# A change to a kernel

A Trainium2 kernel in raw Bass. Each change is traced through the code before it is run; then its result is given, and at the end why.

## The inputs

From the reference program:

~~~python
D_MODEL = 1024
BATCH = 1
SEQ = 2048
DEPTH = 1
CTX_LEN = 256
GRID_W = 64
D_MIX = D_MODEL
CHUNK = 128
EPS = 1e-6
RET_HEADS = 4
RET_WIDTH = D_MIX // 2
RET_DK = RET_WIDTH // RET_HEADS
RET_DV = RET_WIDTH // RET_HEADS
ROPE_BASE = 10000.0
SSD_WIDTH = D_MIX - RET_WIDTH
SSD_HEADDIM = 64
SSD_HEADS = SSD_WIDTH // SSD_HEADDIM
SSD_GROUPS = 2
SSD_HPG = SSD_HEADS // SSD_GROUPS
SSD_STATE = 128
SSD_CONV = 5
SSD_CONV_CH = SSD_WIDTH + 2 * SSD_GROUPS * SSD_STATE
D_PROJ = 4 * RET_WIDTH + SSD_WIDTH + SSD_CONV_CH + 2 * SSD_HEADS
MOE_GROUPS = 4
EXPERTS_PER_GROUP = 8
N_EXPERTS = MOE_GROUPS * EXPERTS_PER_GROUP
TOP_K = 2
D_EXPERT = D_MODEL // 2
MOE_BLOCK = 128
kernel_name = "hybrid_retention_ssd_hmoe_prefix_dit"
~~~

The reference program's inputs, by name, type and shape:

~~~text
x: float32 [1, 2048, 1024]
c: float32 [1, 1024]
ctx: float32 [1, 256, 1024]
c_ctx: float32 [1024]
w_mod: float32 [1, 1024, 6144]
b_mod: float32 [1, 6144]
norm_pre_mix: float32 [1, 1024]
norm_post_mix: float32 [1, 1024]
norm_pre_ffn: float32 [1, 1024]
norm_post_ffn: float32 [1, 1024]
w_in: float32 [1, 1024, 3600]
w_out: float32 [1, 1024, 1024]
ret_decay_f: float32 [1, 4]
ret_decay_b: float32 [1, 4]
ret_gn_w: float32 [1, 512]
ssd_conv_w: float32 [1, 5, 1024]
ssd_conv_b: float32 [1, 1024]
ssd_dt_bias_f: float32 [1, 8]
ssd_dt_bias_b: float32 [1, 8]
ssd_a_log_f: float32 [1, 8]
ssd_a_log_b: float32 [1, 8]
ssd_d: float32 [1, 8]
ssd_norm_w: float32 [1, 512]
moe_w_rg: float32 [1, 1024, 4]
moe_b_rg: float32 [1, 4]
moe_w_re: float32 [1, 4, 1024, 8]
moe_b_re: float32 [1, 4, 8]
moe_w_gate: float32 [1, 32, 1024, 512]
moe_w_up: float32 [1, 32, 1024, 512]
moe_w_down: float32 [1, 32, 512, 1024]
~~~

## The kernel

This version passes the check below. Parts that the changes do not touch are left out, as marked.

~~~python
import math
from contextlib import ExitStack
import numpy as np
import concourse.bass as bass
from concourse import mybir
F32 = mybir.dt.float32
I32 = mybir.dt.int32
F32R = mybir.dt.float32r
U32 = mybir.dt.uint32
ALU = mybir.AluOpType
ACT = mybir.ActivationFunctionType
AX = mybir.AxisListType.X
P = 128
# ... lines 14 to 19 left out
NL = SEQ // P
# ... lines 21 to 41 left out
    def __init__(self, sem, per=1, credit=0):
        self.sem, self.per, self.credit = sem, per, credit
    def at(self, turn, n=None):
        return turn * self.per + (self.credit + (self.per if n is None else n))
# ... lines 46 to 48 left out
    def sem(self, slot):
        return self.sems[slot]
    def at(self, use):
        return use * (16 * self.dmas) + (16 * self.dmas + self.credit)
# ... lines 53 to 55 left out
def one_after_the_other(nc, *parts):
    with nc.Block() as block:
        @block.sync
        def _(sp):
# ... lines 60 to 62 left out
        def _(pool):
# ... lines 64 to 66 left out
        def _(pe):
# ... lines 68 to 70 left out
        def _(act):
# ... lines 72 to 74 left out
        def _(dve):
# ... lines 76 to 85 left out
    def counter(self, name, per=1, credit=0):
        return Counter(self.semaphore(name), per, credit)
    def landing(self, name, slots=1, dmas=1, credit=0):
        return Landing([self.semaphore(f"{name}{s}") for s in range(slots)], dmas, credit)
# ... lines 90 to 95 left out
    def at(self, name, shape, offset, dt=F32):
        return self.nc.alloc_sbuf_tensor_at(name, shape, dt, offset=offset)
# ... lines 98 to 110 left out
def pairs(eng, first, last):
    with eng.Fori(0, (last - first) // 2) as i:
# ... lines 113 to 149 left out
def tile_of(dram, t, lo=None, hi=None):
# ... lines 151 to 157 left out
def front(nc, kit, io, g, dram):
# ... lines 159 to 181 left out
    LAST = {c: n + 1 for n, (c, _) in enumerate(PIECES)}
    def is_ctx(p, t):
        return t == 0
    def made(p, t):
        return [o for o, (c, _) in enumerate(OUTS[p]) if not (is_ctx(p, t) and c in ("q", "g", "z"))]
# ... lines 187 to 197 left out
    with ExitStack() as st:
# ... lines 199 to 220 left out
        wm = [kit.at(f"w_mod{i}", [P, KD, 512], at) for i, at in enumerate((hh_at, hl_at, g["w_low_at"], g["w_high_at"]))]
        w_first = kit.at("w_first", [P, RING, 2, 512], under)
        place = kit.places(rope_at)
        both = place("c_both", [P, KD, P])
# ... lines 225 to 326 left out
        def pieces_of(chunk):
            return [n for n, (c, _) in enumerate(PIECES) if c == chunk]
# ... lines 329 to 331 left out
        def _(sp):
# ... lines 333 to 442 left out
            for n, d in enumerate("fb"):
# ... lines 444 to 504 left out
        def _(pool):
# ... lines 506 to 520 left out
        def _(act):
# ... lines 522 to 681 left out
        def _(pe):
# ... lines 683 to 702 left out
            def products(p, s, o):
# ... lines 704 to 709 left out
                if c[:2] == "ch":
                    for b in range(2):
                        w = slice((2 * j + b) * P, (2 * j + b + 1) * P)
                        for k in range(KD):
                            for n, (a, h) in enumerate(((wh, hh), (wh, hl), (wl, hh))):
                                m = nc.tensor.matmul(bank[:, b * 2 * P:(b + 1) * 2 * P], a[:, PLACE[c], k, w], h[:, s, k], start=(k == 0 and n == 0), stop=(k == KD - 1 and n == 2))
                    return m
                if c == "dt":
                    for k in range(KD):
                        for n, h in enumerate((hh, hl)):
# ... lines 720 to 722 left out
                for k in range(KD):
                    for n, (h, high_) in enumerate(((hh, True), (hh, False), (hl, True))):
# ... lines 725 to 768 left out
            for t in range(NGR):
                if t:
                    pe.wait_ge(hTl.sem, hTl.at(t))
                for o, (c, j) in enumerate(OUTS[0]):
# ... lines 773 to 786 left out
            def dt_sums():
                pe.wait_ge(small_in.sem(0), small_in.at(0))
                pe.wait_ge(dstep.sem, 15)
                for d, tris in enumerate(((0, 1, 4), (2, 3, 4))):
                    for n, tri in enumerate(tris):
# ... lines 792 to 815 left out
        def _(dve):
# ... lines 817 to 979 left out
            def steps_and_decays():
# ... lines 981 to 1006 left out
                for h in range(RH):
                    last = V.scalar_tensor_tensor(out=g["DT"][:, h], in0=rel[:, 0], scalar=lg[:, 0, h:h + 1], in1=g["DT"][:, h], op0=ALU.mult, op1=ALU.add)
                step(last)
# ... lines 1010 to 1015 left out
            def taps(t, b):
                for k in range(1, CONV):
                    for i, c in enumerate((2 * b, 2 * b + 1)):
# ... lines 1019 to 1048 left out
def states(nc, kit, io, g, dram):
    TURNS = NT + NCT
    with ExitStack() as st:
# ... lines 1052 to 1083 left out
        def _(sp):
# ... lines 1085 to 1094 left out
        def _(pool):
            pool.sem_inc(kds.sem, kds.credit)
# ... lines 1097 to 1109 left out
        def _(pe):
            pe.sem_inc(turned.sem, turned.credit)
            pe.sem_inc(ups.sem, ups.credit)
# ... lines 1113 to 1133 left out
        def _(act):
            act.sem_inc(bts.sem, bts.credit)
# ... lines 1136 to 1146 left out
        def _(dve):
            dve.sem_inc(xws.sem, xws.credit)
            dve.sem_inc(news.sem, news.credit)
# ... lines 1150 to 1166 left out
def mixing(nc, kit, io, g, dram, st):
# ... lines 1168 to 1193 left out
    bank = kit.ps("m_bank", [P, 8, 512], st)
# ... lines 1195 to 1199 left out
    y_out = kit.landing("m_y_out", 2, credit=16)
# ... lines 1201 to 1204 left out
    kds = kit.counter("m_k_decayed", 1, credit=1)
    xws = kit.counter("m_x_weighted", 1, credit=1)
    prod = kit.counter("m_products", 3, credit=3)
    exps = kit.counter("m_decays_exp", 1, credit=1)
    sTs = kit.counter("m_scores_decayed", 1, credit=1)
    spreads = kit.counter("m_steps_spread", 1)
    gate = kit.counter("m_decays_gated", 2, credit=2)
    yret = kit.counter("m_y_ret", 1, credit=1)
    yssd = kit.counter("m_y_ssd", 2, credit=2)
    upr = kit.counter("m_ret_update_ready", 1, credit=1)
    ups = kit.counter("m_ssd_update_ready", 1, credit=1)
    dec = kit.counter("m_state_decayed", 2, credit=2)
    news = kit.counter("m_state_ready", 2, credit=2)
    nms = kit.counter("m_minus_mean_ready")
    stats = kit.counter("m_head_stats", 2)
    rstd = kit.counter("m_rstd", 2)
    eps_added = kit.counter("m_eps_added", 2)
    yrs = kit.counter("m_ret_normed", 2, credit=2)
    ysum = kit.counter("m_ssd_summed", 4, credit=4)
    ssq = kit.counter("m_ssd_ssq", 1, credit=1)
    ssd_gated = kit.counter("m_ssd_gated", 1, credit=1)
    ret_gated = kit.counter("m_ret_gated", 1, credit=1)
    yssdn = kit.counter("m_ssd_normed", 1, credit=1)
    w_out_in = kit.landing("w_out_in", dmas=KD)
    mod_in = kit.landing("m_mod_in")
    first_in = kit.landing("r_first_rows_in", dmas=4)
    g["mixed"], g["mixed_out"], g["mod_in"], g["mixed_sum"] = yssdn, y_out, mod_in, ysum
    wn_whole = kit.counter("m_w_out_gain_ready")
    g["w_scaled"] = w_scaled = kit.counter("m_w_out_scaled", KD)
    zero = kit.sb("m_zero", [P, D // 2], stack=st)
    zeroed = kit.counter("m_zeroed")
    ys_init = kit.landing("rows_summed_init", dmas=NL + 1)
    def turns(eng, body):
        body(-1, -1, 1)
        with eng.Fori(0, NL // 2 - 1) as i:
            for s in range(2):
                body(i * 2 + s, i, s)
        for s in range(2):
            body(NL - 2 + s, NL // 2 - 1, s)
    def there(t):
        return not isinstance(t, int) or 0 <= t < NL
    def by(v, n):
        return v.rearrange("p (h e) -> p h e", h=n)
    def sync(sp):
        for s in range(2):
            sp.sem_inc(y_out.sem(s), y_out.credit)
        def load(t, use, s, tile):
            sp.wait_ge(turned.sem, turned.at(t - 2, 2))
            sp.wait_ge(kds.sem, kds.at(t - 2))
            issue_qk(s, tile)
            sp.wait_ge(yssd.sem, yssd.at(t - 2))
            issue_u(s, tile)
            sp.wait_ge(upr.sem, upr.at(t - 2))
# ... lines 1258 to 1273 left out
        sp.dma_start(g["mod"][:].rearrange("p a b -> p (a b)"), dram["mod"].to_broadcast([P, 4 * D])).then_inc(mod_in.sem(0), 16)
# ... lines 1275 to 1277 left out
        def clear(n):
            rows = dram["ys"][n * P:(n + 1) * P, :].rearrange("p (h d) -> p h d", h=2)
# ... lines 1280 to 1286 left out
        sp.wait_ge(mod_in.sem(0), mod_in.at(0))
        for s in range(2):
            sp.dma_start(g["r_x"][:, s], tile_of(io["x"].rearrange("o (t p) d -> (o t) p d", p=P), s)).then_inc(first_in.sem(0), 16)
            sp.wait_ge(y_out.sem(s), y_out.at(0))
            sp.dma_start(g["r_y"][:, s], tile_of(dram["y"], s + NCT)).then_inc(first_in.sem(0), 16)
        sp.wait_ge(first_in.sem(0), first_in.at(0))
    def gpsimd(pool):
        nc.gpsimd.memset(zero[:], 0.0).then_inc(zeroed.sem, 1)
        for x in (davs, kds, dec, ssd_gated, ret_gated):
            pool.sem_inc(x.sem, x.credit)
# ... lines 1297 to 1300 left out
        def body(t, use, s):
# ... lines 1302 to 1311 left out
            if there(t):
                pool.wait_ge(yrs.sem, yrs.at(t, 2))
                pool.wait_ge(y_out.sem(s), y_out.at(use - 1))
                pool.wait_ge(tok_in.sem(s), tok_in.at(use))
                nc.gpsimd.tensor_tensor(yc[:, s, 0:512], yr[:], tok[:, s, 512:1024], ALU.mult).then_inc(ret_gated.sem, 1)
                pool.wait_ge(ysum.sem, ysum.at(t, 4))
                pool.wait_ge(yssdn.sem, yssdn.at(t - 1))
# ... lines 1319 to 1326 left out
    def tensor(pe):
        for x in (turned, prod, yret, yssd, upr, ups):
            pe.sem_inc(x.sem, x.credit)
# ... lines 1330 to 1339 left out
        def body(t, use, s):
            n, nuse = 1 - s, use + s
            if there(t):
# ... lines 1343 to 1347 left out
                pe.wait_ge(yrs.sem, yrs.at(t - 1))
# ... lines 1349 to 1363 left out
            if there(t):
# ... lines 1365 to 1375 left out
                pe.wait_ge(ysum.sem, ysum.at(t - 1))
# ... lines 1377 to 1382 left out
            if there(t + 1):
# ... lines 1384 to 1395 left out
                pe.wait_ge(ysum.sem, ysum.at(t, 2))
# ... lines 1397 to 1401 left out
    def scalar(act):
        for x in (left, exps, ssq, yrs, yssdn):
            act.sem_inc(x.sem, x.credit)
# ... lines 1405 to 1411 left out
        def last(t):
# ... lines 1413 to 1418 left out
        def body(t, use, s):
            if last(t):
# ... lines 1421 to 1428 left out
            if there(t):
                act.wait_ge(nms.sem, nms.at(t))
                act.wait_ge(ret_gated.sem, ret_gated.at(t - 1))
                for h in range(RH):
                    m = nc.scalar.activation(yr[:, h * P:(h + 1) * P], bank[:, 0, h * P:(h + 1) * P], ACT.Identity, bias=nm[:, h:h + 1], scale=rs[:, h:h + 1])
                    if h % 2:
                        m.then_inc(yrs.sem, 1)
            if there(t + 1):
                act.wait_ge(turned.sem, turned.at(t + 1, 3))
                act.wait_ge(yssd.sem, yssd.at(t))
                nc.scalar.activation(xs[:], bank[:, 2], ACT.Copy).then_inc(left.sem, 1)
                act.wait_ge(turned.sem, turned.at(t + 1, 4))
                act.wait_ge(ups.sem, ups.at(t))
                nc.scalar.activation(bt[:], bank[:, 3, 0:SG * P], ACT.Copy).then_inc(left.sem, 1)
            if there(t):
                act.wait_ge(ssd_gated.sem, ssd_gated.at(t))
                nc.scalar.activation(sq[:], t1[:], ACT.Square, accum_out=rs[:, 4:5]).then_inc(ssq.sem, 1)
            if there(t + 1):
                act.wait_ge(prod.sem, prod.at(t + 1))
                nc.scalar.activation(L[:].rearrange("p h n -> p (h n)"), bank[:, 5:7].rearrange("p a b -> p (a b)"), ACT.Exp).then_inc(exps.sem, 1)
            if there(t):
                act.wait_ge(rstd.sem, rstd.at(t, 2))
                act.wait_ge(y_out.sem(s), y_out.at(use - 1))
                nc.scalar.activation(yc[:, s, 512:D], t1[:], ACT.Copy, scale=rs[:, 5:6]).then_inc(yssdn.sem, 1)
                act.wait_ge(ret_gated.sem, ret_gated.at(t))
                act.wait_ge(yssdn.sem, yssdn.at(t))
                act.dma_start(tile_of(dram["y"], t + NCT), yc[:, s]).then_inc(y_out.sem(s), 16)
# ... lines 1456 to 1463 stand in the diff
        nc.vector.tensor_scalar(g["wn"][:, 4:KD], g["wn"][:, 4:KD], 512.0 ** 0.5, None, ALU.mult).then_inc(wn_whole.sem, 1)
        dve.wait_ge(wn_whole.sem, wn_whole.at(0))
        for c in range(4):
            nc.vector.tensor_scalar(skip[:, c], g["ident"][:, :], g["dcol"][:, c:c + 1], None, ALU.mult).then_inc(skips.sem, 1)
        def body(t, use, s):
            if there(t):
                tile = t + NCT
                dve.wait_ge(spreads.sem, spreads.at(t))
                dve.wait_ge(prod.sem, prod.at(t, 2))
                nc.vector.tensor_tensor(G[:].rearrange("p (c r) n -> p c r n", c=SG), G[:].rearrange("p (c r) n -> p c r n", c=SG),
                                        bank[:, 7, 0:SG * P].rearrange("p (c n) -> p c n", c=SG).unsqueeze(2).to_broadcast([P, SG, SH // SG, P]), ALU.mult).then_inc(gate.sem, 1)
                dve.wait_ge(exps.sem, exps.at(t))
                dve.wait_ge(gate.sem, gate.at(t, 1))
                nc.vector.tensor_tensor(L[:], L[:], G[:], ALU.mult).then_inc(gate.sem, 1)
                dve.wait_ge(yret.sem, yret.at(t))
                for h in range(RH):
                    m = nc.vector.bn_stats(bn[:, h], bank[:, 0, h * P:(h + 1) * P])
                m.then_inc(stats.sem, 1)
                dve.wait_ge(stats.sem, stats.at(t, 1))
                dve.wait_ge(upr.sem, upr.at(t))
                dve.wait_ge(dec.sem, dec.at(t))
                nc.vector.tensor_tensor(g["sf"][:, 1 - s, 0], sd[:, 0], bank[:, 4], ALU.add).then_inc(news.sem, 1)
                for h in range(RH):
# ... lines 1487 to 1493 left out
            if there(t):
                dve.wait_ge(rstd.sem, rstd.at(t, 1))
                dve.wait_ge(yrs.sem, yrs.at(t - 1))
# ... lines 1497 to 1499 left out
                nc.vector.tensor_tensor(by(t3[:], SH), by(bank[:, 5], SH), heads(tile_row(g["E"], tile, 0), SP_), ALU.mult).then_inc(ysum.sem, 1)
                nc.vector.tensor_tensor(by(t2[:], SH), by(bank[:, 6], SH), heads(tile_row(g["E"], tile, 3), SP_), ALU.mult).then_inc(ysum.sem, 1)
                dve.wait_ge(ups.sem, ups.at(t))
                nc.vector.tensor_tensor(g["sf"][:, 1 - s, 1], sd[:, 1], bank[:, 7], ALU.add).then_inc(news.sem, 1)
                dve.wait_ge(ysum.sem, ysum.at(t, 2))
                nc.vector.tensor_tensor(t3[:], t3[:], t2[:], ALU.add).then_inc(ysum.sem, 1)
                dve.wait_ge(yssd.sem, yssd.at(t, 2))
                dve.wait_ge(ysum.sem, ysum.at(t, 3))
                nc.vector.tensor_tensor(t3[:], t3[:], bank[:, 1], ALU.add).then_inc(ysum.sem, 1)
# ... lines 1509 to 1517 left out
def residual(nc, kit, io, g, dram, st):
# ... lines 1519 to 1538 left out
    pT = kit.ps("r_pT", [P, KD, P], st)
    py = kit.ps("r_py", [P, 2, 2, 512], st)
# ... lines 1541 to 1561 left out
    both = kit.sb("o_both", [P, 2, NE], stack=st)
# ... lines 1563 to 1567 left out
    dn = kit.sb("o_dn", [P, 1], stack=st)
    wr2 = kit.sb("o_wr2", [P, 2, NE], stack=st)
    sl = kit.sb("o_sl", [P, 2], stack=st)
    nf = kit.sb("o_counts", [1, NE], stack=st)
    nb = kit.sb("o_nb", [1, NE], I32, stack=st)
    o_in = kit.landing("o_const_in", dmas=2)
    spare_in = kit.landing("o_spare_in")
    ruled = kit.counter("o_const_ready", 10)
    ids_init = kit.landing("o_ids_init", dmas=5)
    ids_out = kit.landing("o_ids_out", dmas=2)
    zeroed = kit.counter("o_zeroed", 5)
    cleared = kit.counter("o_first_rows_cleared")
    spared = kit.counter("o_spare_rows_set")
    step = kit.counter("o_step")
    chosen = kit.counter("o_chosen")
    ranks_read = kit.counter("o_ranks_read")
    placed = kit.counter("o_placed")
    asked = kit.counter("o_exp_done", 2)
    ranked = kit.counter("o_ranked")
    counted = kit.counter("o_counted")
    w_l = kit.landing("r_w_in", dmas=NG + 3)
    y_in = kit.landing("r_y_in", 2)
    x_in = kit.landing("r_x_in", 2)
    x1_out = kit.landing("r_x1_out", 2, credit=16)
# ... lines 1592 to 1597 stand in the diff
    yTh = kit.counter("r_yT_high_ready")
    yTl = kit.counter("r_yT_low_ready")
    prod = kit.counter("r_product")
    ssq_y = kit.counter("r_ssq_y")
    ssq_x = kit.counter("r_ssq_x1")
    eps_y = kit.counter("r_eps_added_y")
    eps_x = kit.counter("r_eps_added_x1")
    rstd_y = kit.counter("r_rstd_y")
    rstd_x = kit.counter("r_rstd_x1")
    yns = kit.counter("r_y_normed")
    x1s = kit.counter("r_x1_ready")
    h2m = kit.counter("r_h2_scaled")
    h2s = kit.counter("r_h2_ready")
    hTt = kit.counter("r_h_transposed", credit=1)
    hTs = kit.counter("r_hT_ready")
    lgp = kit.counter("r_logits_product", credit=1)
    lgs = kit.counter("r_logits_ready", 2, credit=2)
    def turns(eng, body):
        for t in range(-1, NL + 1):
            body(t, t // 2, t % 2)
# ... lines 1618 to 1626 stand in the diff
        def load_y(t, use, s):
            sp.dma_start(y[:, s], tile_of(dram["y"], t + NCT)).then_inc(y_in.sem(s), 16)
        def load_x(t, use, s):
            sp.dma_start(x[:, s], tile_of(io["x"].rearrange("o (t p) d -> (o t) p d", p=P), t)).then_inc(x_in.sem(s), 16)
# ... lines 1631 to 1636 stand in the diff
        one = w_l.sem(0)
        sp.dma_start(wr[:, :, 0:NG], io["moe_w_rg"].rearrange("o (k p) n -> p (o k) n", p=P)).then_inc(one, 16)
        for n in range(NG):
            sp.dma_start(wr[:, :, NG + n * EPG:NG + (n + 1) * EPG], io["moe_w_re"][0, n].rearrange("(k p) e -> p k e", p=P)).then_inc(one, 16)
        sp.dma_start(br[:, 0:NG], io["moe_b_rg"].to_broadcast([P, NG])).then_inc(one, 16)
        sp.dma_start(br[:, NG:NG + NE], io["moe_b_re"].rearrange("o g e -> o (g e)").to_broadcast([P, NE])).then_inc(one, 16)
        for t in range(2, NL):
            sp.wait_ge(yTt.sem, yTt.at(t - 2))
            load_y(t, t // 2, t % 2)
            sp.wait_ge(x1s.sem, x1s.at(t - 2))
            load_x(t, t // 2, t % 2)
            if 3 <= t < 9:
                if t == 3:
                    sp.wait_ge(wls.sem, wls.at(KD - 1))
                third, n = divmod(t - 3, 2)
                load_sixth(sp, io, g["e_raw"], 0, third, n, g["e_w_in"].sem(third))
    def gpsimd(pool):
        pool.wait_ge(g["mixed"].sem, g["mixed"].at(NL - 1))
        nc.gpsimd.memset(none[:, :, 0], SKIP).then_inc(zeroed.sem, 1)
        nc.gpsimd.memset(none[:, :, 2], 0).then_inc(zeroed.sem, 1)
        for s in range(2):
            nc.gpsimd.memset(l8[:, s], -3.0e38).then_inc(zeroed.sem, 1)
        nc.gpsimd.memset(summed[:, 0], 0.0).then_inc(zeroed.sem, 1)
        pool.wait_ge(zeroed.sem, zeroed.at(0))
# ... lines 1661 to 1672 left out
        nc.gpsimd.tensor_scalar(g["spare"][:], row[:, 0:1], SEQ, None, ALU.add).then_inc(ruled.sem, 1)
        for k in range(2):
            nc.gpsimd.tensor_scalar(token[:, :, k, 0], row[:], 0, None, ALU.add).then_inc(ruled.sem, 1)
            nc.gpsimd.tensor_scalar(token[:, :, k, 1], row[:], 0, None, ALU.add).then_inc(ruled.sem, 1)
        def scatter(r):
            if r == 0:
                pool.wait_ge(ids_init.sem(0), ids_init.at(0))
                pool.wait_ge(ruled.sem, ruled.at(0))
            pool.wait_ge(placed.sem, placed.at(r))
            for k in range(2):
                pool.indirect_dma_start(dram["ids"], bass.IndirectOffsetOnAxis(ap=g["slots"][:, k, r:r + 1], axis=0), token[:, r, k], None).then_inc(ids_out.sem(0), 16)
        def body(t, use, s):
            if there(t - 1):
                pool.wait_ge(ssq_x.sem, ssq_x.at(t - 1))
                rstd_root(nc, g, pool, eps_x, t - 1, 1, ss[:, 3:4], ss[:, 1:2], D).then_inc(rstd_x.sem, 1)
            if there(t - 4) and t < NL:
                scatter(t - 4)
            if there(t):
                pool.wait_ge(ssq_y.sem, ssq_y.at(t))
                rstd_root(nc, g, pool, eps_y, t, 1, ss[:, 2:3], ss[:, 0:1], D).then_inc(rstd_y.sem, 1)
            if t == NL - 1:
                scatter(NL - 4)
            if t == NL:
# ... lines 1696 to 1701 stand in the diff
        for s in range(2):
            pool.wait_ge(h2_out.sem(s), h2_out.at(NL // 2 - 1))
        pool.wait_ge(g["e_ids_in"].sem(0), g["e_ids_in"].at(0))
        pool.indirect_dma_start(g["e_x"][:], None, dram["h2"], bass.IndirectOffsetOnAxis(ap=g["e_ids"][:, 0:1], axis=0), bounds_check=SEQ - 1, oob_is_err=False).then_inc(g["e_x_in"].sem(0), 16)
    def tensor(pe):
        pe.wait_ge(g["mixed_sum"].sem, g["mixed_sum"].at(NL - 1))
        pe.wait_ge(g["mod_in"].sem(0), g["mod_in"].at(0))
        for x_ in (hTt, lgp):
            pe.sem_inc(x_.sem, x_.credit)
        ident = g["ident"][:, :]
        def products(t, s):
            if there(t - 2):
                pe.wait_ge(yns.sem, yns.at(t - 2))
            pe.wait_ge(yTh.sem, yTh.at(t))
            pe.wait_ge(yTl.sem, yTl.at(t))
            for k in range(KD):
                if t == NL - 1 and k == KD - 2:
                    ranks(t - 3)
                pe.wait_ge(wls.sem, wls.at(k))
                for part, with_ in ((0, wh), (0, wl), (1, wh)):
                    for n in range(2):
                        m = nc.tensor.matmul(py[:, s, n], yT[:, s, part, k], with_[:, k, n * 512:(n + 1) * 512], start=(k == 0 and part == 0 and with_ is wh),
                                             stop=(k == KD - 1 and part == 1))
            m.then_inc(prod.sem, 1)
        def logits(r):
            pe.wait_ge(w_l.sem(0), w_l.at(0))
            pe.wait_ge(hTs.sem, hTs.at(r))
            pe.wait_ge(lgs.sem, lgs.at(r - 1))
            for k in range(KD):
                m = nc.tensor.matmul(pl[:, 0:NG + NE], hT[:, r % 2, k], wr[:, k], start=(k == 0), stop=(k == KD - 1))
            m.then_inc(lgp.sem, 1)
        def ranks(r):
            pe.wait_ge(chosen.sem, chosen.at(r))
            if r:
                pe.wait_ge(ranks_read.sem, ranks_read.at(r - 1))
            else:
                pe.wait_ge(zeroed.sem, zeroed.at(0))
                pe.wait_ge(ruled.sem, ruled.at(0))
            nc.tensor.matmul(pr[:, 0:NE], g["tri"][:, 3], both[:, r % 2], start=True, stop=False)
            nc.tensor.matmul(pr[:, 0:NE], g["tri"][:, 4], summed[:, r % 3], start=False, stop=True).then_inc(ranked.sem, 1)
            if r == NL - 1:
                nc.tensor.matmul(pr[:, NE:2 * NE], g["tri"][:, 4], both[:, r % 2], start=True, stop=False)
                nc.tensor.matmul(pr[:, NE:2 * NE], g["tri"][:, 4], summed[:, r % 3], start=False, stop=True).then_inc(counted.sem, 1)
        def keep_busy(n):
            pe.wait_ge(yns.sem, yns.at(NL - 2))
            for _ in range(n):
                nc.tensor.matmul(py[:, NL % 2, 0], ident, g["mod"][:, 0, 0:512], start=True, stop=True)
        def body(t, use, s):
            if there(t + 1):
                pe.wait_ge(y_in.sem(1 - s), y_in.at(use + s))
                if there(t - 2):
                    pe.wait_ge(hTs.sem, hTs.at(t - 2))
                elif there(t):
                    pe.wait_ge(yTl.sem, yTl.at(t))
                for k in range(KD):
# ... lines 1757 to 1763 stand in the diff
            if there(t - 1):
                pe.wait_ge(h2s.sem, h2s.at(t - 1))
                if there(t + 1):
                    pe.wait_ge(yTl.sem, yTl.at(t + 1))
                else:
                    pe.wait_ge(hTs.sem, hTs.at(t - 2))
                for k in range(KD):
                    m = nc.tensor.transpose(pT[:, k], h2[:, 1 - s, k * P:(k + 1) * P], ident)
                m.then_inc(hTt.sem, 1)
            if there(t - 2) and t < NL:
                logits(t - 2)
            if there(t - 3) and t < NL - 1:
                ranks(t - 3)
            if t == NL - 1:
                keep_busy(3)
                logits(NL - 2)
                keep_busy(1)
            if t == NL:
                ranks(NL - 3)
                logits(NL - 1)
                ranks(NL - 2)
                ranks(NL - 1)
        turns(pe, body)
    def scalar(act):
        act.wait_ge(g["mixed"].sem, g["mixed"].at(NL - 1))
# ... lines 1789 to 1794 left out
            nc.scalar.activation(ex[:, r % 2], v8[:, r % 2, 0:1], ACT.Exp, bias=v8[:, r % 2, 1:2], scale=-1.0).then_inc(asked.sem, 1)
        def body(t, use, s):
            if there(t - 1):
                act.wait_ge(x1s.sem, x1s.at(t - 1))
                nc.scalar.activation(sq[:], x1[:, 1 - s], ACT.Square, accum_out=ss[:, 1:2]).then_inc(ssq_x.sem, 1)
                act.dma_start(tile_of(dram["x1"], t - 1), x1[:, 1 - s]).then_inc(x1_out.sem(1 - s), 16)
            if t == NL:
                act.wait_ge(g["e_w_in"].sem(0), g["e_w_in"].at(0))
                act.wait_ge(prod.sem, prod.at(NL - 1))
                for n in range(2):
                    part = slice(n * THIRD // 2, (n + 1) * THIRD // 2)
                    nc.scalar.activation(eh[:, part], g["e_raw"][:, 0, part], ACT.Copy).then_inc(ewhs.sem, 1)
            if isinstance(t, int) and t == -1:
                for k in range(1):
                    nc.scalar.activation(wh[:, k], w[:, k], ACT.Copy).then_inc(whs.sem, 1)
            if there(t + 1):
                act.wait_ge(yTt.sem, yTt.at(t + 1))
                if there(t - 1):
                    act.wait_ge(prod.sem, prod.at(t - 1))
                nc.scalar.activation(yT[:, 1 - s, 0], pT[:], ACT.Copy).then_inc(yTh.sem, 1)
            if isinstance(t, int) and t == -1:
                for k in range(1, KD):
                    nc.scalar.activation(wh[:, k], w[:, k], ACT.Copy).then_inc(whs.sem, 1)
            if t == NL - 1:
                weights(t - 3)
            if there(t):
                act.wait_ge(prod.sem, prod.at(t))
                if there(t - 1):
                    act.wait_ge(ssq_x.sem, ssq_x.at(t - 1))
                    act.wait_ge(yns.sem, yns.at(t - 1))
                nc.scalar.activation(sq[:], py[:, s].rearrange("p a b -> p (a b)"), ACT.Square, accum_out=ss[:, 0:1]).then_inc(ssq_y.sem, 1)
            if there(t - 1):
                act.wait_ge(hTt.sem, hTt.at(t - 1))
                act.wait_ge(lgp.sem, lgp.at(t - 3)) if there(t - 3) else None
                nc.scalar.activation(hT[:, 1 - s], pT[:], ACT.Copy).then_inc(hTs.sem, 1)
                act.dma_start(tile_of(dram["h2"].rearrange("(t p) d -> t p d", p=P), t - 1), h2[:, 1 - s]).then_inc(h2_out.sem(1 - s), 16)
            if there(t - 3) and t < NL - 1:
                weights(t - 3)
            if t == NL:
                for r in range(NL - 3, NL):
                    weights(r)
        turns(act, body)
        for s in range(2):
            act.wait_ge(x1_out.sem(s), x1_out.at(NL // 2 - 1))
            act.wait_ge(h2_out.sem(s), h2_out.at(NL // 2 - 1))
    def vector(dve):
        dve.wait_ge(g["mixed"].sem, g["mixed"].at(NL - 1))
        dve.wait_ge(g["mod_in"].sem(0), g["mod_in"].at(0))
        dve.sem_inc(lgs.sem, lgs.credit)
        V = nc.vector
        done = [0]
        def link(ins):
            done[0] += 1
            ins.then_inc(step.sem, 1)
# ... lines 1849 to 1963 left out
def experts(nc, kit, io, g, dram, st):
# ... lines 1965 to 1976 left out
    g["x1_rest"] = kit.at("x1_rest", [P, NL - EARLY, D], g["rows_at"])
    pX, py, pl, pr = g["r_banks"]
    pG = py[:, 0].rearrange("p h (n f) -> p h n f", n=2)
    pY = py[:, 1]
    pH = [half[:].rearrange("p (c q) -> p c q", q=P) for half in (pl, pr)]
    w_in = g["e_w_in"]
    ids_in, x_in = g["e_ids_in"], g["e_x_in"]
    y_out = kit.landing("e_y_out", credit=-16)
    held_on = kit.counter("e_rows_held_on")
    taken = kit.counter("e_rows_taken")
    none = kit.counter("e_rows_none", 2)
    whs, wls = g["e_whs"], g["e_wls"]
    xTt = kit.counter("e_x_transposed", 1, credit=1)
    xTs = kit.counter("e_xT_high_ready", 1, credit=1)
    xTl = kit.counter("e_xT_low_ready", 1, credit=1)
    prodG = kit.counter("e_gate_up", 2, credit=2)
    sgs = kit.counter("e_silu", 2, credit=2)
    hids = kit.counter("e_hidden", 2, credit=6)
    hTt = kit.counter("e_hidden_transposed", 2, credit=2)
    hTs = kit.counter("e_hT_high_ready", 2, credit=2)
    hTl = kit.counter("e_hT_low_ready", 2, credit=2)
    prodY = kit.counter("e_down", 1, credit=1)
    ya = kit.counter("e_y_act", 1, credit=3)
# ... lines 2000 to 2006 stand in the diff
        count = eng.alloc_register("e_block")
        eng.reg_mov(count, 0)
        at = eng.alloc_register("e_row")
        left = eng.alloc_register("e_blocks_left")
        def one(following):
            body(eng.snap(count, min_val=0, max_val=2 * NE), eng.snap(at, min_val=0, max_val=NE * STRIDE - P), following)
            eng.reg_add(count, count, 1)
            eng.reg_add(at, at, P)
        def expert(e, following):
            blocks = eng.value_load(g["blocks"][0:1, bass.ds(e, 1)], min_val=1, max_val=MAXB)
            eng.reg_mov(at, e * STRIDE)
            if enter:
                enter(e)
            if following is None:
                with eng.Fori(0, blocks) as j:
                    one(None)
            else:
                eng.reg_mov(left, blocks)
                with eng.If_ne(left, 1):
                    with eng.Fori(1, blocks) as j:
                        one(None)
                one(following)
        eng.wait_ge(g["blocks_known"].sem, g["blocks_known"].at(0))
        with eng.Fori(0, NE - 1) as e:
            expert(e, e + 1)
        expert(NE - 1, None)
        return count
    def sync(sp):
        def load(e):
            for third in range(3):
                sp.wait_ge(wls.sem, wls.at(e - 1, 2 * third + 2))
                load_third(sp, io, raw, e, third, w_in.sem(third))
        sp.wait_ge(x_in.sem(0), x_in.at(0))
        with sp.Fori(1, NE // 4) as e:
            load(e)
        for t in range(EARLY, NL):
            sp.dma_start(early_x1(g, t), dram["x1"][t]).then_inc(x1_early.sem(0), 16)
        with sp.Fori(NE // 4, NE) as e:
            load(e)
        for third in range(3):
            sp.wait_ge(wls.sem, wls.at(NE - 1, 2 * third + 2))
# ... lines 2048 to 2055 stand in the diff
            pool.sem_inc(junk.sem, 1)
            pool.wait_ge(taken.sem, taken.at(b - 1))
            pool.sem_inc(junk.sem, 1)
            nc.gpsimd.tensor_copy(held[:, 0:2], held[:, 1:3]).then_inc(held_on.sem, 1)
        def take(b):
            pool.wait_ge(held_on.sem, held_on.at(b))
            pool.sem_inc(junk.sem, 1)
            nc.gpsimd.tensor_copy(held[:, 2], ids[:]).then_inc(taken.sem, 1)
        def gather(b):
            pool.wait_ge(xTt.sem, xTt.at(b - 1))
            pool.sem_inc(junk.sem, 1)
            pool.indirect_dma_start(xb[:], None, dram["h2"], bass.IndirectOffsetOnAxis(ap=ids[:, 0:1], axis=0), bounds_check=SEQ - 1, oob_is_err=False).then_inc(x_in.sem(0), 16)
        def scatter(b):
            pool.wait_ge(held_on.sem, held_on.at(b))
            pool.sem_inc(junk.sem, 1)
            pool.wait_ge(ya.sem, ya.at(b - 3))
            pool.wait_ge(yd.sem, yd.at(b - 3))
            pool.wait_ge(none.sem, none.at(0))
            pool.sem_inc(junk.sem, 1)
            pool.indirect_dma_start(dram["ys"], bass.IndirectOffsetOnAxis(ap=held[:, 0, 1:2], axis=0), y[:], None, compute_op=ALU.add).then_inc(y_out.sem(0), 16)
        def landed(b):
            pool.wait_ge(y_out.sem(0), y_out.at(b))
            pool.sem_inc(junk.sem, 1)
        def load(b, row, following):
# ... lines 2080 to 2083 left out
            pool.sem_inc(junk.sem, 1)
# ... lines 2085 to 2088 left out
            pool.sem_inc(junk.sem, 1)
# ... lines 2090 to 2092 left out
            pool.sem_inc(junk.sem, 1)
        pool.sem_inc(held_on.sem, 1)
        pool.sem_inc(taken.sem, 1)
# ... lines 2096 to 2099 left out
        for n in (1, 2):
            pool.wait_ge(held_on.sem, held_on.at(b + (n - 1)))
            pool.wait_ge(taken.sem, taken.at(b))
            pool.sem_inc(junk.sem, 1)
            pool.wait_ge(hids.sem, hids.at(b + (n - 3)))
            pool.sem_inc(junk.sem, 1)
# ... lines 2106 to 2108 left out
        pool.sem_inc(summed_up.sem, 1)
    def tensor(pe):
        for x_ in (xTt, prodG, hTt, prodY):
            pe.sem_inc(x_.sem, x_.credit)
# ... lines 2113 to 2125 left out
        def body(b, row, following, e=None):
# ... lines 2127 to 2138 left out
            def down(k, part, with_, first=False, last=False):
                for n in range(2):
                    c0 = k * D + n * 512
                    m = nc.tensor.matmul(pY[:, n], hT[:, part, k], with_[:, 2, c0:c0 + 512], start=first, stop=last)
                return m
            turn_h(b, 0)
            turn_x(b + 1)
            pe.wait_ge(ya.sem, ya.at(b - 1))
            pe.wait_ge(yd.sem, yd.at(b - 1))
            pe.wait_ge(wls.sem, wls.at(expert_of[0], 6))
            pe.wait_ge(hTs.sem, hTs.at(b, 1))
            for k in (0, 1):
                down(k, 0, wh, first=(k == 0))
                down(k, 0, wl)
            turn_h(b, 1)
            pe.wait_ge(hTl.sem, hTl.at(b, 1))
            for k in (0, 1):
                down(k, 1, wh)
            pe.wait_ge(hTs.sem, hTs.at(b, 2))
            for k in (2, 3):
                down(k, 0, wh)
                down(k, 0, wl)
            pe.wait_ge(hTl.sem, hTl.at(b, 2))
            for k in (2, 3):
                m = down(k, 1, wh, last=(k == 3))
            m.then_inc(prodY.sem, 1)
# ... lines 2165 to 2171 stand in the diff
    def scalar(act):
        for x_ in (xTs, sgs, hTs, ya):
            act.sem_inc(x_.sem, x_.credit)
        def xT_copy(b):
            act.wait_ge(xTt.sem, xTt.at(b))
            act.wait_ge(prodG.sem, prodG.at(b - 1))
            nc.scalar.activation(xT[:, 0], pX[:], ACT.Copy).then_inc(xTs.sem, 1)
        def high(e, third):
            act.wait_ge(w_in.sem(third), w_in.at(e))
            for n in range(2):
                part = slice(n * HALF, (n + 1) * HALF)
                nc.scalar.activation(wh[:, third, part], raw[:, third, part], ACT.Copy).then_inc(whs.sem, 1)
        def body(b, row, following):
            for half in range(2):
                act.wait_ge(prodG.sem, prodG.at(b, half + 1))
                nc.scalar.activation(sg[:, half], pG[:, half, 0], ACT.Silu).then_inc(sgs.sem, 1)
                if following is not None and half == 0:
                    high(following, 0)
            for half in range(2):
                act.wait_ge(hTt.sem, hTt.at(b, half + 1))
                act.wait_ge(prodY.sem, prodY.at(b - 1))
                nc.scalar.activation(hT[:, 0, 2 * half:2 * half + 2], pH[half][:, 0:2], ACT.Copy).then_inc(hTs.sem, 1)
                if half == 0:
# ... lines 2195 to 2198 left out
            act.wait_ge(y_out.sem(0), y_out.at(b + 2))
# ... lines 2200 to 2206 left out
    def vector(dve):
        for x_ in (xTl, hids, hTl, yd, wls):
            dve.sem_inc(x_.sem, x_.credit)
# ... lines 2210 to 2216 left out
        def low(e, third):
            for n in range(2):
                part = slice(n * HALF, (n + 1) * HALF)
                dve.wait_ge(whs.sem, whs.at(e, 2 * third + n + 1))
                nc.vector.tensor_tensor(wl[:, third, part], raw[:, third, part], wh[:, third, part].bitcast(F32), ALU.subtract).then_inc(wls.sem, 1)
        def body(b, row, following):
            for half in range(2):
                dve.wait_ge(sgs.sem, sgs.at(b, half + 1))
                dve.wait_ge(hTt.sem, hTt.at(b - 1, half + 1))
                if half == 0:
                    dve.wait_ge(held_on.sem, held_on.at(b + 2))
                nc.vector.scalar_tensor_tensor(out=hid[:, half * 256:(half + 1) * 256], in0=sg[:, half], scalar=held[:, 1, 2:3].bitcast(F32), in1=pG[:, half, 1], op0=ALU.mult, op1=ALU.mult).then_inc(hids.sem, 1)
                if following is not None and half == 0:
                    low(following, 0)
            for half in range(2):
                dve.wait_ge(hTs.sem, hTs.at(b, half + 1))
                nc.vector.tensor_tensor(hT[:, 1, 2 * half:2 * half + 2], pH[half][:, 0:2], hT[:, 0, 2 * half:2 * half + 2].bitcast(F32), ALU.subtract).then_inc(hTl.sem, 1)
                if half == 0:
                    xT_low(b + 1)
            if following is not None:
                low(following, 1)
            dve.wait_ge(prodY.sem, prodY.at(b))
            dve.wait_ge(y_out.sem(0), y_out.at(b + 2))
# ... lines 2240 to 2245 stand in the diff
        xT_low(0)
        low(0, 2)
# ... lines 2248 to 2253 stand in the diff
    return g["e_raw"][:, t // 4, t % 4 * D:(t % 4 + 1) * D]
def combine(nc, kit, io, g, dram):
    GROUP = 2
    with ExitStack() as st:
        kit.fill("c_fill_first", 2048, st)
        assert nc.sbuf_base == g["e_w_room"]
        kit.sb("c_yy_room", [P, NL, D], stack=st)
        yy = g["c_yy"]
        sq = kit.sb("c_sq", [P, D], stack=st)
        ss = kit.sb("c_ss", [P, 2, NL], stack=st)
        y_in, x1_early = g["c_y_in"], g["x1_early"]
        o_out = kit.landing("c_out", dmas=NL)
        ssq = kit.counter("c_ssq")
        eps_added = kit.counter("c_eps_added")
        rstd = kit.counter("c_rstd")
        gained = kit.counter("c_rows_gained")
        outs = kit.counter("c_out_ready")
        block = st.enter_context(nc.Block())
        @block.sync
        def _(sp):
            for t in range(NL):
                sp.wait_ge(outs.sem, outs.at(t))
                sp.dma_start(io["out0"][0, t * P:(t + 1) * P, :], yy[:, t]).then_inc(o_out.sem(0), 16)
            sp.wait_ge(o_out.sem(0), o_out.at(0))
# ... lines 2278 to 2284 stand in the diff
        @block.gpsimd
        def _(pool):
            for n in range(NL // GROUP):
                pool.wait_ge(ssq.sem, ssq.at(n * GROUP + GROUP - 1))
                span = slice(n * GROUP, (n + 1) * GROUP)
                rstd_root(nc, g, pool, eps_added, n, 1, ss[:, 1, span], ss[:, 0, span], D).then_inc(rstd.sem, 1)
        @block.vector
        def _(dve):
            def gain(t):
                dve.wait_ge(ssq.sem, ssq.at(t))
                nc.vector.tensor_tensor(yy[:, t], yy[:, t], g["mod"][:, 3], ALU.mult).then_inc(gained.sem, 1)
            for t in range(GROUP):
                gain(t)
            dve.wait_ge(x1_early.sem(0), x1_early.at(0))
            for t in range(NL):
                if t + GROUP < NL:
                    gain(t + GROUP)
                dve.wait_ge(rstd.sem, rstd.at(t // GROUP))
                dve.wait_ge(gained.sem, gained.at(t))
                nc.vector.scalar_tensor_tensor(out=yy[:, t], in0=yy[:, t], scalar=ss[:, 1, t:t + 1], in1=early_x1(g, t), op0=ALU.mult, op1=ALU.add).then_inc(outs.sem, 1)
def program(nc, io):
    kit = Kit(nc)
    g = globals_of(kit)
    def scratch(name, shape):
        return nc.dram_tensor(name, shape, F32).ap()
    dram = {
# ... lines 2311 to 2317 left out
        "y": scratch("mixed", (NT, P, D)),
# ... lines 2319 to 2321 left out
        "ys": scratch("rows_summed", (SEQ + P, D)),
    }
    first_only, rows, tables, mixing_only = (ExitStack() for _ in range(4))
# ... lines 2325 to 2327 left out
    for stage in (front, states, mixing, combine):
# ... lines 2329 to 2335 left out
        if stage is mixing:
            kit.retire()
            with ExitStack() as st:
                mixed = mixing(nc, kit, io, g, dram, st)
# ... lines 2340 to 2349 left out
            with ExitStack() as st:
                routed = residual(nc, kit, io, g, dram, st)
                one_after_the_other(nc, mixed, routed, experts(nc, kit, io, g, dram, st))
# ... lines 2353 to 2387 left out
def kernel(**inputs):
# ... lines 2389 to 2394 left out
    for name, a in {**given, **constants()}.items():
        arrays[f"in_{name}_dram"] = a
        io[name] = nc.dram_tensor(f"in_{name}_dram", a.shape, _mybir.dt.from_np(a.dtype), kind="ExternalInput").ap()
    for i, (shape, dtype) in enumerate(_OUTS):
        dt = _mybir.dt.from_np(np.dtype(dtype))
        io[f"out{i}"] = nc.dram_tensor(f"out_{i}_dram", shape, dt, kind="ExternalOutput").ap()
# ... lines 2401 to 2404 left out
~~~

## The check

Each version is built for the chip and then run in the instruction-level simulator with its race detector on. The run must end, and the outputs must be finite and agree with the reference within bounds. A version can fail by a data race, a semaphore race, a deadlock, NaN or inf, wrong values, a read of memory that it has not written, or a refusal by the build. The simulator fills memory that was never written with NaN and refuses most reads of bytes that still belong to an earlier tile.

## Change 1, to the kernel above

~~~diff
--- before.py
+++ after.py
@@ -1456,8 +1456,6 @@
                 if s and not last(t):
                     scale_row(use)
         turns(act, body)
-        for s in range(2):
-            act.wait_ge(y_out.sem(s), y_out.at(NL // 2 - 1))
     def vector(dve):
         for x in (qdec, xws, sTs, gate, news, ysum):
             dve.sem_inc(x.sem, x.credit)
@@ -1592,6 +1590,7 @@
     h2_out = kit.landing("r_h2_out", 2, credit=16)
     g["x1_out"], g["h2_out"] = x1_out, h2_out
     g["blocks_known"] = known = kit.counter("o_blocks_known")
+    g["ids_issued"] = kit.counter("o_ids_all_issued")
     whs = kit.counter("r_w_high_ready")
     wls = kit.counter("r_w_low_ready")
     yTt = kit.counter("r_y_transposed")
@@ -1618,9 +1617,6 @@
     def there(t):
         return 0 <= t < NL
     def sync(sp):
-        sp.wait_ge(g["mixed"].sem, g["mixed"].at(NL - 1))
-        for s in range(2):
-            sp.wait_ge(g["mixed_out"].sem(s), g["mixed_out"].at(NL // 2 - 1))
         for s in range(2):
             sp.sem_inc(x1_out.sem(s), 16)
             sp.sem_inc(h2_out.sem(s), 16)
@@ -1631,6 +1627,9 @@
         for s in range(2):
             sp.sem_inc(y_in.sem(s), 16)
             sp.sem_inc(x_in.sem(s), 16)
+        sp.wait_ge(g["mixed"].sem, g["mixed"].at(NL - 1))
+        for s in range(2):
+            sp.wait_ge(g["mixed_out"].sem(s), g["mixed_out"].at(NL // 2 - 1))
         sp.dma_start(spare[:], io["rel"][:, 2, :]).then_inc(spare_in.sem(0), 16)
         sp.dma_start(iota[:], io["iota8"]).then_inc(o_in.sem(0), 16)
         sp.dma_start(row[:], io["tokens"]).then_inc(o_in.sem(0), 16)
@@ -1696,6 +1695,7 @@
                 for r in range(NL - 3, NL):
                     scatter(r)
         turns(pool, body)
+        pool.sem_inc(g["ids_issued"].sem, 1)
         pool.wait_ge(ids_out.sem(0), ids_out.at(NL - 1))
         pool.dma_start(g["e_ids"][:], dram["ids"][0:P, :]).then_inc(g["e_ids_in"].sem(0), 16)
         pool.wait_ge(cleared.sem, cleared.at(0))
@@ -1757,7 +1757,7 @@
                     m = nc.tensor.transpose(pT[:, k], y[:, 1 - s, k * P:(k + 1) * P], ident)
                 m.then_inc(yTt.sem, 1)
                 if t == -1:
-                    for _ in range(4):
+                    for _ in range(3):
                         nc.tensor.matmul(py[:, 1, 0], ident, g["mod"][:, 0, 0:512], start=True, stop=True)
             if there(t):
                 products(t, s)
@@ -2000,7 +2000,7 @@
     yd = kit.counter("e_y_dve", 1, credit=3)
     junk = kit.counter("e_paused")
     g["x1_early"] = x1_early = kit.landing("c_x1_early_in", dmas=NL)
-    g["c_y_in"] = kit.landing("c_y_in", NL)
+    g["c_y_in"] = kit.landing("c_y_in", len(LOADS))
     summed_up = kit.counter("c_rows_summed")
     g["c_yy"] = kit.at("c_yy", [P, NL, D], g["e_w_room"])
     def over_blocks(eng, body, enter=None):
@@ -2048,8 +2048,8 @@
             for t in range(4 * third, 4 * third + 4):
                 sp.dma_start(early_x1(g, t), dram["x1"][t]).then_inc(x1_early.sem(0), 16)
         sp.wait_ge(summed_up.sem, summed_up.at(0))
-        for t in range(NL):
-            sp.dma_start(g["c_yy"][:, t], dram["ys"][t * P:(t + 1) * P, :]).then_inc(g["c_y_in"].sem(t), 16)
+        for n, (t, last) in enumerate(LOADS):
+            sp.dma_start(g["c_yy"][:, t:last], dram["ys"][t * P:last * P, :].rearrange("(t p) d -> p t d", p=P)).then_inc(g["c_y_in"].sem(n), 16)
     def gpsimd(pool):
         def shift(b):
             pool.wait_ge(hids.sem, hids.at(b - 3))
@@ -2165,7 +2165,7 @@
         expert_of = [None]
         def enter(e):
             expert_of[0] = e
-        for _ in range(14):
+        for _ in range(11):
             nc.tensor.matmul(py[:, 0, 0], ident, g["mod"][:, 0, 0:512], start=True, stop=True)
         turn_x(0)
         over_blocks(pe, body, enter)
@@ -2240,6 +2240,7 @@
             nc.vector.tensor_copy(y[:, 512:D], pY[:, 1]).then_inc(yd.sem, 1)
             if following is not None:
                 low(following, 2)
+        dve.wait_ge(g["ids_issued"].sem, g["ids_issued"].at(0))
         low(0, 0)
         nc.vector.memset(y[:], 0.0).then_inc(none.sem, 1)
         low(0, 1)
@@ -2248,6 +2249,7 @@
         over_blocks(dve, body)
     return Programs(sync, gpsimd, tensor, scalar, vector)
 EARLY = 12
+LOADS = ((0, 1), (1, 2), (2, 4), (4, 8), (8, 12), (12, 16))
 def early_x1(g, t):
     if t >= EARLY:
         return g["x1_rest"][:, t - EARLY]
@@ -2278,7 +2280,9 @@
         @block.scalar
         def _(act):
             for t in range(NL):
-                act.wait_ge(y_in.sem(t), y_in.at(0))
+                for n, (t0, last) in enumerate(LOADS):
+                    if t == t0:
+                        act.wait_ge(y_in.sem(n), y_in.at(0))
                 if t:
                     act.wait_ge(ssq.sem, ssq.at(t - 1))
                 nc.scalar.activation(sq[:], yy[:, t], ACT.Square, accum_out=ss[:, 0, t:t + 1]).then_inc(ssq.sem, 1)
~~~

### Trace

1. The hunks, in order.
 - a. Mixing `scalar` loses its closing waits on `y_out.sem(0/1)`, `at(NL // 2 - 1)`.
 - b. `g["ids_issued"]` is a new counter, one per turn.
 - c. Residual `sync` moves the waits on `mixed` and `mixed_out` below the `sem_inc`s of `x1_out`, `h2_out`, `y_in` and `x_in`.
 - d. Pool increments `ids_issued` after its turns.
 - e. The PE fillers into `py[:, 1, 0]` go from 4 to 3.
 - f. `c_y_in` goes from 16 slots to `len(LOADS)` = 6, and the `ys` loads are grouped.
 - g. The experts' PE fillers into `py[:, 0, 0]` go from 14 to 11.
 - h. DVE waits for `ids_issued` before `low(0, 0)`.
 - i. `LOADS` is defined at module level.
 - j. Combine's ACT waits only at the first tile of a group.

2. Hunks f, i and j. The groups are 0, 1, 2–3, 4–7, 8–11 and 12–15, which cover 16 tiles once. For n = 3, `g["c_yy"][:, 4:8]` is [128, 4, 1024], and rows 512:1024 rearranged to `p t d` have the same shape. For n = 0 both sides are [128, 1, 1024]. `c_yy` is SBUF with partitions in dim 0, so the DMA is legal. Each slot gets one DMA, so `at(0)` is 16. ACT waits at t = 0, 1, 2, 4, 8, 12. Tile 5 follows the t = 4 wait on the same queue, and its group had landed by then. DVE's `gain(t)` waits `ssq.at(t)`, which follows. `LOADS` is bound before any kernel call. The last group starts at 12 and ends at 16 = NL. These hunks close.

3. Hunks b, d and h. Can DVE's new wait block Pool? DVE reaches `low(0, 0)` after its whole residual program. Pool's turns need `ssq_x`, `ssq_y`, `placed`, `ruled` and `ids_init`, and none of the printed producers lies in DVE's experts part. After `scatter` for NL-3..NL-1 Pool runs `pool.sem_inc(g["ids_issued"].sem, 1)`, and `at(0)` is 1. There is one increment and one wait. The wait is only extra delay for `low`, whose data order still comes from `whs`. PE's experts program waits for `wls`, which DVE supplies once Pool has issued, and no printed Pool wait before the increment needs experts' PE. No cycle appears.

4. Hunks e and g. The fillers use `start=True, stop=True` and nobody reads them. `products(0)` writes `py[:, 0]`, and `products(1)` starts `py[:, 1, n]` with `start` again. In the experts, `down` and gate/up start their own groups. Only durations change. The remaining question is who used these banks before, which belongs to hunk c.

5. Hunk c, the semaphores. SP ends mixing with `sp.wait_ge(first_in.sem(0), first_in.at(0))`, so the first two rows of `r_x` and `r_y` have landed when SP runs `sp.sem_inc(y_in.sem(s), 16)`. `y_in.at(0)` = 16. The next increment of slot 0 is `load_y(2, ...)`, behind `yTt.at(0)`. The counts hold. The loads of later `dram["y"]` tiles still follow both `mixed_out` waits, so the DRAM read after write is ordered.

6. Hunk c, what the old order gave PE. PE's residual program starts with `pe.wait_ge(g["mixed_sum"].sem, g["mixed_sum"].at(NL - 1))`, which is DVE's `ysum` at 4 + 64 = 68, then `mod_in`. At t = -1, s = 1 and use = -1, so it waits `y_in.sem(0)` for `at(0)`. Both `there(t - 2)` and `there(t)` are false, so no other wait stands before `nc.tensor.transpose(pT[:, k], y[:, 1 - s, ...])`. Before the change, `y_in` came after SP's wait on `mixed` = `yssdn` at turn NL-1. That is an ACT increment later in ACT's queue than its PSUM reads of that turn. After the change, `y_in` says only that `first_in` landed and that SP got through mixing.

7. Which PSUM does `pT` cover? `m_bank` is [128, 8, 512] fp32, all eight 2 KiB banks. `r_pT` is [128, 8, 128] fp32 = 4 KiB, two banks, `r_py` takes four, and `pl` and `pr` account for the rest. Mixing's stack is closed before residual allocates, so `pT` lies over two of the mixing banks. If allocation goes upward in declaration order, with `pT` the first, it is banks 0 and 1. The allocator's body is left out.

8. Who reads banks 0 and 1 last in turn NL-1 = 15? Bank 1 is read by DVE's `tensor_tensor(t3, t3, bank[:, 1])`, the fourth `ysum`. PE waits for exactly that. Bank 0 is read by DVE's `bn_stats`, earlier on DVE and followed by its own `stats` wait, and by ACT's four `activation(yr..., bank[:, 0, ...], ACT.Identity, ...)`, which increment `yrs`.

9. Does the fourth `ysum` of turn 15 imply that ACT's bank 0 reads are done? DVE's printed waits are `rstd.at(15, 1)`, `yrs.at(14)`, `ups.at(15)`, `ysum.at(15, 2)`, `yssd.at(15, 2)` and `ysum.at(15, 3)`. The `yrs` wait covers turn 14 only. `yssd` comes from PE, whose printed waits in turn 15 are `yrs.at(14)` and `ysum.at(14)`. `rstd.at(15, 1)` is Pool's and precedes ACT's read, which needs `nms.at(15)` after it. The printed waits on ACT's turn-15 results are Pool's `yrs.at(t, 2)` for `ret_gated`, ACT's own waits, and the `mixed` waits. The first is not printed as feeding `ysum`. Some PE and DVE lines are left out. No printed line closes the question.

10. Could SP supply the edge by another route? Its mixing loads wait on turn t-2, at most turn 13. The two early `y` rows need `y_out.at(0)`, the first stores. None names ACT's turn 15. PE's transposes into bank 0 (k = 0..3) can therefore meet ACT's reads of bank 0. The Trainium skill's PSUM page says a TensorE write and a ScalarE read on one bank × quadrant raise `PSUM_COLLISION` and the reader gets wrong data, and that the bank must be semaphore-guarded. ACT may well finish sooner, since DVE still has several 512-wide operations to run, but that is duration and not order.

11. Hunk a, the SBUF side. `act.dma_start(tile_of(dram["y"], t + NCT), yc[:, s])` reads `yc` asynchronously. The removed waits were what kept ACT's first residual writes, `wh[:, 0]` and, after `yTt`, `yT[:, 0, 0]`, behind the last stores. SP's wait no longer stands before `y_in`. `mixed` at NL-1 signals the write of `yc`, not the DMA's read of it. `wh`, `wl` and `yT` are large, and residual reuses the closed stack's space. Whether one of them covers `yc` is in left-out lines, so this is a second possible race of the same kind and is not proved.

12. ACT's `yT` copy itself reads `pT` after `yTt` and follows ACT's mixing work on its own queue, so it adds no PSUM fault. The fillers into `py[:, 1, 0]` fall on bank 4 under step 7's placement. DVE's `news` read of bank 4 precedes `ysum` 4 on DVE, so that access closes.

13. Weighing. The load grouping, the new counter and the filler counts close. The first place met is the start of residual's PE program, where the only link to ACT's last bank 0 read ran through SP's moved waits on `mixed` and `mixed_out`. The in-flight read of `yc` after the removed ACT wait is second and less certain. No hang, shape or space fault shows. The forecast is a data race on PSUM, with the reservation that left-out lines could hold an ordering wait or a different bank placement.

Verdict before the run: it fails with a data race (chance of passing: 30 in 100).

### Result

The version failed with a data race.

~~~text
PsumBankConflict: PSUM bank conflict (core 0): PE WRITE(r_pT) and the earlier Activation READ(m_bank) both use PSUM bank 0, partitions 0-31, and nothing orders them: the earlier instruction is Activation instruction #794 and engine PE is only synchronized with Activation instructions through #787.
Prior Instruction I-12293 : ACT Activation out=[dt.float32@m_yr_set+384:[[512, 128], [1, 128]]] in=[dt.float32@m_bank_set+384:[[4096, 128], [1, 128]], dt.float32@m_minus_mean_set+3:[[4, 128], [1, 1]], dt.float32@m_rs_set+3:[[8, 128], [1, 1]], 0] func=ActivationFunctionType.Identity  update:S[m_ret_normed]++1
Current Instruction I-9830 :  PE Matmult wait:S[r_y_in0]>=16 out=[dt.float32@r_pT_set:[[1024, 128], [1, 128]]] in=[dt.float32@ident_set:[[128, 128], [1, 128]], dt.float32@r_y_set:[[2048, 128], [1, 128]]] start_tensor_calc=True stop_tensor_calc=True is_transpose=True tile_size=(128, 128) tile_position=(0, 0) 
~~~

## Trying a fix

Steps 6 to 9 found it. Activation #794 is the h = 3 read of `bank[:, 0]` (offset 384, `m_ret_normed`). PE's `r_pT` transpose waits for `r_y_in0` >= 16 and is ordered through #787 only. PE itself needs `mixed` at NL-1, incremented later in ACT's queue.

~~~diff
--- before.py
+++ after.py
@@ -1706,4 +1706,5 @@
     def tensor(pe):
         pe.wait_ge(g["mixed_sum"].sem, g["mixed_sum"].at(NL - 1))
+        pe.wait_ge(g["mixed"].sem, g["mixed"].at(NL - 1))
         pe.wait_ge(g["mod_in"].sem(0), g["mod_in"].at(0))
         for x_ in (hTt, lgp):
~~~

`mixed` is `yssdn`; at turn 15 its count is 17, its last increment, which follows all four bank 0 reads on ACT. It needs nothing from residual's PE, so no deadlock is expected. The early `y_in` and the removed ACT wait stay. The remaining risk is step 11: early `wh` or `yT` writes may lie over `yc` while its last stores still read it, which left-out placements decide. Chance of passing: 73 in 100.

The patched version failed with a data race.

~~~text
RaceCondition: Single-core race (core 0)
WRITE(r_sq) without proper synchronization with prior op READ(m_y) that updates m_y_out0 to 144, but this WRITE only waited on m_y_out0 >= 128 since its last clear or decrement (16 increments before that are not counted). The prior op is SDMA packets on HWDGE queue of Activation (qActDynamicHW) engines 0,1,2,3,4,5,6,7,8,9,10,11,12,13,14,15 (#30 on engine 0).
Prior Instruction I-12285 : ACT DMACopy wait:S[m_ssd_normed]>=16 out=[dt.float32@mixed_set+2097152:[[1024, 128], [1, 1024]]] in=[dt.float32@m_y_set:[[2048, 128], [1, 1024]]] queue=qActDynamicHW mode=Copy oob_is_err=True cce_op=AluOpType.bypass single_packet=False ant_dge_precooked=True  update:S[m_y_out0]+=16
[cut]
~~~

### A second try, on top of the first

The first fault is gone; a second one that it hid now shows. ACT writes `r_sq` over `m_y` slot 0 while ACT's last store of `yc[:, 0]` may still read it. `y_out` has credit 16, so `at(NL // 2 - 1)` = 7 * 16 + 16 + 16 = 144, the count that store brings. ACT's last wait for slot 0, at turn 14, is `at(6)` = 128. `mixed` signals only that `yc` was written. The deleted closing waits covered the reuse, and the moved SP waits no longer stand before `y_in`. The first `sq` write is in body(0). A wait for both slots at that body's start guards it, ACT's next `yT` copy and whatever follows `yTh` or `ssq_y`, while the work of t = -1 keeps its early start. The message is cut before the current instruction.

~~~diff
--- before.py
+++ after.py
@@ -1796,4 +1796,7 @@
             nc.scalar.activation(ex[:, r % 2], v8[:, r % 2, 0:1], ACT.Exp, bias=v8[:, r % 2, 1:2], scale=-1.0).then_inc(asked.sem, 1)
         def body(t, use, s):
+            if t == 0:
+                for n in range(2):
+                    act.wait_ge(g["mixed_out"].sem(n), g["mixed_out"].at(NL // 2 - 1))
             if there(t - 1):
                 act.wait_ge(x1s.sem, x1s.at(t - 1))
~~~

Both slots reach 144 from stores that ACT has already issued, so the wait cannot deadlock, and SP waits for the same counts. It stands before the first `sq` write; later users of that space behind `ssq_y` inherit it. The `wh`, `wl` and `yT` writes needed for `prod` at turn 0 preceded the reported write without a message. Another fault hidden in the experts or in left-out lines remains possible. Chance of passing: 82 in 100.

The patched version passed the check.

The pass confirms both orders in the simulator; the patched version was not run on a chip. It cures both faults with more order than needed: "PE itself needs `mixed`" overstates it, since `yrs` at NL-1 is enough for the bank 0 reads. The second wait holds back ACT's `yT` copy of body(0) as well as `sq`, so part of the removed closing wait returns one body later. "whatever follows `yTh`" holds only from `yTh.at(1)`. The second message names slot 0 only, so the runs do not show that the wait for slot 1 is needed. No hunk was tested alone.

## Why change 1 failed

The rule for the first fault is that two engines' accesses to one PSUM bank in the same quadrant of 32 partitions need an order between them. The simulator's message applies it, and the Trainium skill's PSUM page gives the hardware's side, as step 10 says. SP's wait on `mixed` before the `y_in` increments supplied that order. A chip could raise `PSUM_COLLISION` and return wrong data whenever timing lets the two accesses meet; this was not run on one.

The rule for the second fault is that an engine may write SBUF which a DMA reads only when it is ordered after that DMA's completion; the full count of the DMA's completion semaphore, waited for directly or through another engine's wait, gives that order. The DMA page gives that count as the only sign that all the data has moved, and an increment made when the source was written says nothing of the read. ACT's closing waits on `y_out` in mixing protected the reused bytes. SP's waits on `mixed_out` before `y_in` also ordered the `sq` write, through PE's transposes and `prod`, so it took hunks a and c together to remove that order.

The trace in hindsight. The forecast was right. Steps 6 to 10 decided it: the moved SP wait, the shared bank, and no edge from ACT's turn-15 read. Step 9 is incomplete in "The printed waits on ACT's turn-15 results are": DVE also waits `exps.at(t)`, turn 15's exponent, which ACT issues in body 14, before the read, so it adds no edge. The same step's list "DVE's printed waits are" is also short: it leaves out the printed waits of the first half of DVE's body (`spreads`, `prod`, `exps`, `gate`, `yret`, `stats`, `upr` and `dec`). The first message shows that none of them orders the read before PE's write. Step 7's placement was a guess and step 9 rested on left-out lines; that message settles both for bank 0. Step 11's doubt about `yc` proved right in kind: the second run shows a real race there, but in `sq`, which step 11 never named. The patched version waits for both stores only after the `wh[:, 0]` and first `yT` writes that step 11 suspected, and it passes, so the check found no race in them.

To carry over. When a wait is moved below a semaphore increment at a stage boundary, list every engine that used that increment as its only link to the previous stage's last PSUM accesses, and check each reused bank against each engine that read or wrote it. When a closing wait on a DMA is removed, do the same for each later write to the bytes that the DMA reads.
